# A change to a kernel

A Trainium2 kernel in Tile for eight cores. Each change is traced through the code before it is run; then its result is given, and at the end why.

## The inputs

From the reference program:

~~~python
D_MODEL = 4096
BATCH = 1
SEQ = 256
DEPTH = 1
CHUNK = 64
PLE_DIM = 256
N_Q_HEADS = 32
N_KV_HEADS = 4
GROUP = N_Q_HEADS // N_KV_HEADS
HEAD_DIM = 64
D_ATTN = N_Q_HEADS * HEAD_DIM
D_KV = N_KV_HEADS * HEAD_DIM
WINDOW = 128
WINDOW_CHUNKS = WINDOW // CHUNK
D_CONV = D_MODEL // 2
CONV_WIDTH = 31
N_BRANCHES = 2
RMS_EPS = 1e-6
LN_EPS = 1e-5
D_IN = 3 * D_CONV + 2 * D_ATTN + 2 * D_KV
kernel_name = "hybrid_conformer_conv_swa_sink_block"
_drawn_inputs = setup_float32
def setup_float32(seed: int = 0) -> dict:
    key = jax.random.key(0)
    ks = jax.random.split(key, 19)
    def nrm(k, shape, scale):
        return jax.random.normal(k, shape, jnp.float32) * scale
    return {
        "x": nrm(ks[0], (BATCH, SEQ, D_MODEL), 1.0),
        "p": nrm(ks[1], (DEPTH, BATCH, SEQ, PLE_DIM), 1.0),
        "w_in": nrm(ks[2], (DEPTH, D_MODEL, D_IN), D_MODEL ** -0.5),
        "b_in": nrm(ks[3], (DEPTH, D_IN), 0.02),
        "conv_w": nrm(ks[4], (DEPTH, CONV_WIDTH, D_CONV), CONV_WIDTH ** -0.5),
        "conv_b": nrm(ks[5], (DEPTH, D_CONV), 0.02),
        "conv_ln_g": 1.0 + nrm(ks[6], (DEPTH, D_CONV), 0.02),
        "conv_ln_b": nrm(ks[7], (DEPTH, D_CONV), 0.02),
        "attn_sinks": nrm(ks[8], (DEPTH, N_Q_HEADS), 1.0),
        "w_conv_out": nrm(ks[9], (DEPTH, D_CONV, D_MODEL), D_CONV ** -0.5),
        "w_attn_out": nrm(ks[10], (DEPTH, D_ATTN, D_MODEL), D_ATTN ** -0.5),
        "w_merge": nrm(ks[11], (DEPTH, D_MODEL, N_BRANCHES * D_MODEL), D_MODEL ** -0.5),
        "b_merge": nrm(ks[12], (DEPTH, N_BRANCHES * D_MODEL), 0.02),
        "w_out": nrm(ks[13], (DEPTH, D_MODEL, D_MODEL), D_MODEL ** -0.5),
        "pre_norm_g": 1.0 + nrm(ks[14], (DEPTH, D_MODEL), 0.02),
        "post_norm_g": 1.0 + nrm(ks[15], (DEPTH, D_MODEL), 0.02),
        "w_ple": nrm(ks[16], (DEPTH, PLE_DIM, D_MODEL), PLE_DIM ** -0.5),
        "w_ple_gate": nrm(ks[17], (DEPTH, D_MODEL, D_MODEL), D_MODEL ** -0.5),
        "ple_norm_g": 1.0 + nrm(ks[18], (DEPTH, D_MODEL), 0.02),
    }
def setup_float32(seed=0):
    import zlib
    import numpy as np
    out = dict(_drawn_inputs(seed))
    spreads = {}
    factors = {'conv_ln_g': 15.259,
     'conv_ln_b': 15.903,
     'attn_sinks': 36.86,
     'b_merge': 8.0,
     'pre_norm_g': 2.871,
     'post_norm_g': 14.498,
     'ple_norm_g': 67.256,
     'b_in': 3.68,
     'conv_b': 6.01}
    for name, (base, spread) in spreads.items():
        noise = np.random.default_rng([zlib.crc32(name.encode()), seed]).standard_normal(out[name].shape)
        drawn = base * np.exp(spread * noise) if base else spread * noise
        out[name] = __import__('jax').numpy.asarray(drawn.astype(out[name].dtype))
    for name, factor in factors.items():
        out[name] = (out[name] * factor).astype(out[name].dtype)
    return out
def setup_inputs():
    return {k: jnp.asarray(v).astype(jnp.bfloat16) for k, v in setup_float32(0).items()}
~~~

## The kernel

This version passes the check below.

~~~python
from concourse import mybir
import concourse.bass as bass
from concourse.masks import make_identity
BF = mybir.dt.bfloat16
F32 = mybir.dt.float32
ALU = mybir.AluOpType
ACTF = mybir.ActivationFunctionType
AX = mybir.AxisListType
C8 = ("core_a", "core_b", "hbm")
def input_shard_spec():
    return {
        "conv_w": (None, None, C8),
        "conv_b": (None, C8),
        "conv_ln_g": (None, C8),
        "conv_ln_b": (None, C8),
        "attn_sinks": (None, C8),
        "w_conv_out": (None, None, C8),
        "w_attn_out": (None, None, C8),
        "w_out": (None, None, C8),
        "post_norm_g": (None, C8),
        "w_ple": (None, None, C8),
        "w_ple_gate": (None, None, C8),
        "ple_norm_g": (None, C8),
    }
def kernel(tc, ins, outs):
    with tc.manual_schedule():
        build(tc, ins, outs)
def build(tc, ins, outs):
    nc = tc.nc
    out = outs[0]
    x_in, w_in = ins["x"][0], ins["w_in"][0]
    b_in, w_merge, b_merge = ins["b_in"][0], ins["w_merge"][0], ins["b_merge"][0]
    V, S, P, T = nc.vector, nc.scalar, nc.gpsimd, nc.tensor
    with tc.sbuf_pool(name="cst", bufs=1) as cst, tc.sbuf_pool(name="wp", bufs=8) as wp, \
            tc.sbuf_pool(name="tp", bufs=4) as tp, tc.psum_pool(name="pa", bufs=5) as pa, \
            tc.psum_pool(name="pm", bufs=3) as pm:
        def const(shape, dt, name, tag=""):
            return cst.tile(shape, dt, name=name, tag=tag or name)
        def tmp(shape=(128, 512), dt=F32, name="t", tag="tmp"):
            return tp.tile(list(shape), dt, name=name, tag=tag)
        def acc():
            return pa.tile([128, 512], F32, name="acc", tag="acc")
        def misc(shape=(128, 512), dt=F32):
            return pm.tile(list(shape), dt, name="misc", tag="misc")
        sem_of = {}
        def collective(shared):
            return tc.collective(replica_groups=[list(range(8))], shared_outs=[t[:] for t in shared],
                                 sems=len(shared))
        def bcast_on(cc, dst, src, pat="R p f -> S p R f", sem=None):
            sem = sem_of[id(dst)] if sem is None else sem
            inc = cc.remote_dma_broadcast_einops(dst[:], src[:], remote_sem=sem, repeat=pat)
            cc.wait_inc(sem, inc, acquire=[dst[:]])
        def run(n, body, hooks):
            for i in range(n):
                for f in hooks.get(i, ()):
                    f()
                body(i)
        ld = nc.sync.dma_start
        weight_loads = []
        def ldw(out, in_):
            d = ld(out=out, in_=in_)
            weight_loads.append(d.ins)
            if len(weight_loads) > 4:
                tc.add_manual_dep(d.ins, weight_loads[-5].name,
                                  mybir.DependencyInfo(mybir.DependencyClass.Sync, mybir.DependencyReason.DATA),
                                  reason="bound the queued weight traffic")
        xtag = ["tm00", "tm01", "tm10", "tm11"]
        xt, wA = [None] * 4, [None] * 8
        def load_x(c, eng=nc.sync):
            xt[c] = const([128, 2, 512], BF, f"xt{c}", xtag[c])
            eng.dma_start(out=xt[c][:], in_=x_in[:, 512 * c:512 * c + 512].rearrange("(h p) n -> p h n", p=128))
        def load_wA(c):
            wA[c] = wp.tile([128, 4, 3, 256], BF, name="wA", tag="w")
            for g in range(3):
                ldw(out=wA[c][:, :, g, :],
                   in_=w_in[512 * c:512 * c + 512, bass.ds(pid * 256 + 2048 * g, 256)].rearrange(
                       "(k p) n -> p k n", p=128))
        pg_row = const([18, 128], BF, "pg_row")
        load_x(0, nc.scalar)
        S.dma_start(out=pg_row[0:16, :], in_=ins["pre_norm_g"][0][0:2048].rearrange("(k c) -> k c", c=128))
        pid = nc.partition_id()
        xw = const([128, 2, 256], BF, "xw")
        ld(out=xw[:], in_=x_in[:, bass.ds(pid * 256 + 2048, 256)].rearrange("(h p) n -> p h n", p=128))
        ld(out=pg_row[16:18, :], in_=ins["pre_norm_g"][0][bass.ds(pid * 256 + 2048, 256)].rearrange(
            "(k c) -> k c", c=128))
        load_wA(0)
        sums_y, sums_e = ([const([128, 9, 1], F32, f"sums_{n}{h}") for h in range(2)] for n in "ye")
        for t in (*sums_y, *sums_e):
            V.memset(t[:, 8, :], 4096e-6)
        g_st = const([128, 8, 4], F32, "g_st")
        g_conv = const([128, 8, 2, 256], BF, "g_conv", "r8a")
        g_attn = const([128, 8, 2, 256], BF, "g_attn", "r8b")
        g_m = [const([128, 8, 4, 128], BF, f"g_m{h}", f"gm{h}") for h in range(2)]
        xlo = const([128, 16, 256], BF, "xlo", "x0")
        xhi = const([128, 8, 2, 256], BF, "xhi", "x1")
        g_sx = const([128, 8, 2], F32, "g_sx")
        g_kv = const([128, 8, 128], BF, "g_kv")
        def xg(kt):
            return xlo[:, kt, :] if kt < 16 else xhi[:, (kt - 16) // 2, kt % 2, :]
        g_ys = [sums_y[h][:, 0:8, :] for h in range(2)]
        gx = [const([128, 2, 8, 2, 128], BF, f"g_x1{h}") for h in range(2)]
        g_x1 = [[gx[h][:, q] for q in range(2)] for h in range(2)]
        shared = [xhi, g_sx, g_kv, g_st, g_conv, g_attn, *g_m, *g_ys, *g_x1[0], *g_x1[1]]
        with collective(shared) as cc:
            sem_of.update({id(t): s for t, s in zip(shared, cc.sems)})
            def bcast(dst, src, pat="R p f -> S p R f", cc=cc):
                bcast_on(cc, dst, src, pat)
            ident = const([128, 128], BF, "ident")
            make_identity(nc, ident[:])
            ones = const([128, 128], BF, "ones")
            V.memset(ones[:], 1.0)
            ones1 = const([128, 1], F32, "ones1")
            V.memset(ones1[:], 1.0)
            mhalf = const([128, 4], F32, "mhalf")
            V.memset(mhalf[:], -0.5)
            u = const([128, 2, 288], F32, "u", "s0")
            V.memset(u[:, :, 0:30], 0.0)
            mask = const([128, 128], F32, "mask")
            V.memset(mask[:], 0.0)
            V.memset(mask[0:64, 64:128], -1e30)
            pg_ps = misc([128, 18], BF)
            T.transpose(pg_ps[:], pg_row[:], ident[0:18, 0:18])
            pg = const([128, 18], F32, "pg")
            V.tensor_copy(pg[:], pg_ps[:])
            pxw = misc([128, 2, 256], BF)
            for k in range(2):
                for h in range(2):
                    T.transpose(pxw[:, k, 128 * h:128 * h + 128], xw[:, h, 128 * k:128 * k + 128], ident[:])
            vr = const([80, 128], BF, "vr")
            for g in range(4):
                P.dma_start(out=vr[2 * g:2 * g + 2, :],
                            in_=b_in[bass.ds(pid * 256 + 2048 * g, 256)].rearrange("(j c) -> j c", c=128))
            kvo = (pid >> 1) * 64
            for g in range(2):
                P.dma_start(out=vr[8:9, 64 * g:64 * g + 64], in_=b_in[bass.ds(kvo + 8192 + 256 * g, 64)].unsqueeze(0))
            P.dma_start(out=vr[9:11, :], in_=b_in[bass.ds(pid * 256 + 8704, 256)].rearrange("(j c) -> j c", c=128))
            P.dma_start(out=vr[11:73, :], in_=ins["conv_w"][0].rearrange("t (j c) -> (t j) c", c=128))
            for i, nm in enumerate(("conv_b", "conv_ln_g", "conv_ln_b")):
                P.dma_start(out=vr[73 + 2 * i:75 + 2 * i, :], in_=ins[nm][0].rearrange("(j c) -> j c", c=128))
            sink = const([128, 4], BF, "sink")
            P.dma_start(out=sink[:], in_=ins["attn_sinks"][0].partition_broadcast(128))
            ssq = const([128, 2, 4], F32, "ssq")
            accA = [acc() for _ in range(3)]
            def transposes_x(c):
                px = misc([128, 4, 256], BF)
                for k in range(4):
                    for h in range(2):
                        T.transpose(px[:, k, 128 * h:128 * h + 128], xt[c][:, h, 128 * k:128 * k + 128], ident[:])
                for k in range(4):
                    kt = 4 * c + k
                    V.tensor_scalar(xlo[:, kt, :], px[:, k, :], pg[:, kt:kt + 1], None, ALU.mult)
                for h in range(2):
                    junk = tmp((128, 512), BF, "junk", "junk")
                    S.activation(junk[:], xt[c][:, h, :], ACTF.Square, accum_out=ssq[:, h, c:c + 1])
            vc = const([128, 80], F32, "vc")
            vch = const([128, 80], F32, "vch")
            def vectors():
                vr_ps = misc([128, 80], BF)
                T.transpose(vr_ps[:, 0:79], vr[0:79, :], ident[0:79, 0:79])
                V.tensor_copy(vc[:, 0:79], vr_ps[:, 0:79])
                V.tensor_scalar(vch[:, 0:73], vc[:, 0:73], 0.5, None, ALU.mult)
            def mmA(c, k, g):
                kt = 4 * c + k
                for j in range(2):
                    T.matmul(accA[g][:, 256 * j:256 * j + 256], wA[c][:, k, g, 128 * j:128 * j + 128],
                             xg(kt), start=(kt == 0 and j == 0), stop=(kt == 31),
                             skip_group_check=True)
            xgK = wp.tile([128, 32, 128], BF, name="xgK", tag="w")
            own = (pid & 1) * 128
            def own_tokens(half):
                src = xlo[:] if half == 0 else xhi[:].rearrange("p r k t -> p (r k) t")
                V.tensor_copy(xgK[:, 16 * half:16 * half + 16, :], src[:, :, bass.ds(own, 128)])
            xws = const([128, 2, 256], BF, "xws")
            sxw = const([128, 2], F32, "sxw")
            def send_xw():
                for k in range(2):
                    V.tensor_scalar(xws[:, k, :], pxw[:, k, :], pg[:, 16 + k:17 + k], None, ALU.mult)
                bcast(xhi, xws, "R p k t -> S p R k t")
                for h in range(2):
                    junk = tmp((128, 256), BF, "junk", "junk")
                    S.activation(junk[:], xw[:, h, :], ACTF.Square, accum_out=sxw[:, h:h + 1])
                bcast(g_sx, sxw)
            def rsq(dst, src, scale, eps, n):
                t = tmp((128, n), F32, "rs", "sm")
                V.tensor_scalar(t[:], src, scale, eps, ALU.mult, ALU.add)
                P.tensor_tensor(dst, t[:], mhalf[:, 0:n], ALU.pow)
            def rsq4096(dst, parts):
                t = tmp((128, 1), F32, "rs", "sm")
                V.tensor_reduce(t[:], parts, AX.X, ALU.add)
                P.tensor_tensor(dst, t[:], mhalf[:, 0:1], ALU.pow)
            def rows(cols, n):
                hi = tmp((128, n), BF, "hi", "smb")
                V.tensor_copy(hi[:], cols)
                lo = tmp((128, n), F32, "lo", "sm")
                V.tensor_tensor(lo[:], cols, hi[:], ALU.subtract)
                ps = misc()
                for i in range(n):
                    d = tmp((128, 2, 128), BF, "dg", "dg")
                    V.tensor_scalar(d[:, 0, :], ident[:], cols[:, i:i + 1], None, ALU.mult)
                    V.tensor_scalar(d[:, 1, :], ident[:], lo[:, i:i + 1], None, ALU.mult)
                    T.matmul(ps[:, 128 * i:128 * i + 128], ones[:], d[:, 0, :], start=True, stop=False)
                    T.matmul(ps[:, 128 * i:128 * i + 128], ones[:], d[:, 1, :], start=False, stop=True)
                return ps
            rst = const([128, 2], F32, "rst")
            rbc = const([128, 256], F32, "rbc")
            rbc2 = rbc[:].unsqueeze(1).to_broadcast([128, 2, 256])
            def v2(ap):
                return ap.rearrange("p (j t) -> p j t", j=2)
            hg = const([128, 512], F32, "hg", "s1")
            def rstd():
                ss2 = const([128, 2], F32, "ss2")
                V.tensor_reduce(ss2[:], ssq[:], AX.X, ALU.add)
                ss3 = const([128, 2], F32, "ss3")
                V.tensor_reduce(ss3[:], g_sx[:].rearrange("p r h -> p h r"), AX.X, ALU.add)
                V.tensor_tensor(ss2[:], ss2[:], ss3[:], ALU.add)
                rsq(rst[:], ss2[:], 1.0 / 4096, 1e-6, 2)
            def rstd_rows():
                rps = rows(rst[:], 2)
                S.copy(rbc[:], rps[:, 0:256])
            transposes_x(0)
            load_x(1)
            for c in range(8):
                if c < 7:
                    load_wA(c + 1)
                if c < 2:
                    load_x(c + 2)
                if c < 2:
                    order = [(k, g) for g in range(3) for k in range(4)]
                else:
                    order = [(k, g) for k in range(4) for g in range(3)]
                for i, (k, g) in enumerate(order):
                    if i == 4 and c < 3:
                        transposes_x(c + 1)
                        if c == 0:
                            send_xw()
                    if i == 0 and c == 7:
                        vectors()
                    if i == 8 and c == 7:
                        rstd_rows()
                    mmA(c, k, g)
                if c == 4:
                    own_tokens(0)
                    own_tokens(1)
                    rstd()
            def glu():
                za, zb, zg = tmp(), tmp(), tmp()
                V.tensor_tensor(v2(zb[:]), v2(accA[1][:]), rbc2, ALU.mult)
                V.tensor_tensor(v2(za[:]), v2(accA[0][:]), rbc2, ALU.mult)
                V.tensor_tensor(v2(zg[:]), v2(accA[2][:]), rbc2, ALU.mult)
                tb = tmp()
                for j in range(2):
                    sl = slice(256 * j, 256 * j + 256)
                    S.activation(tb[:, sl], zb[:, sl], ACTF.Tanh, scale=0.5, bias=vch[:, 2 + j:3 + j])
                    V.tensor_scalar(za[:, sl], za[:, sl], vc[:, j:j + 1], None, ALU.add)
                    V.scalar_tensor_tensor(u[:, j, 30:286], tb[:, sl], 1.0, za[:, sl], ALU.add, ALU.mult)
                for j in range(2):
                    sl = slice(256 * j, 256 * j + 256)
                    S.activation(hg[:, sl], zg[:, sl], ACTF.Tanh, scale=0.5, bias=vch[:, 4 + j:5 + j])
                    S.activation(zg[:, sl], zg[:, sl], ACTF.Identity, bias=vc[:, 4 + j:5 + j])
                conv_taps(0, 2)
                V.scalar_tensor_tensor(hg[:], hg[:], 1.0, zg[:], ALU.add, ALU.mult)
                conv_taps(2, 6)
            sel = const([64, 128], BF, "sel")
            V.tensor_copy(sel[:, 0:64], ident[0:64, 0:64])
            V.tensor_copy(sel[:, 64:128], ident[0:64, 0:64])
            qT = const([128, 2, 256], BF, "qT")
            kvT = const([128, 256], BF, "kvT")
            kT = const([128, 256], BF, "kT")
            vb = const([128, 3, 64], BF, "vb")
            pT = [const([128, 2, 2, 128], BF, f"pT{e}") for e in range(2)]
            pbs = [None, None]
            def attn_evac():
                zk = tmp()
                V.tensor_tensor(zk[:, 0:128], accK[:, 0:128], rbc[:, bass.ds(own, 128)], ALU.mult)
                kvh = const([128, 128], BF, "kvh")
                S.activation(kvh[:], zk[:, 0:128], ACTF.Identity, bias=vc[:, 8:9])
                bcast(g_kv, kvh)
                zq = tmp()
                V.tensor_tensor(v2(zq[:]), v2(accQ[:]), rbc2, ALU.mult)
                for j in range(2):
                    S.activation(qT[:, j, :], zq[:, 256 * j:256 * j + 256], ACTF.Identity, bias=vc[:, 6 + j:7 + j])
            def attn_kv():
                V.tensor_copy(kvT[:].rearrange("p (r t) -> p r t", r=2), g_kv[:, bass.ds(pid & 6, 2), :])
                k2p = misc([128, 256])
                T.matmul(k2p[:], sel[:], kvT[0:64, :], start=True, stop=True)
                S.copy(kT[:], k2p[:])
                vp = misc([128, 3, 128], BF)
                for i in range(3):
                    T.transpose(vp[:, i, :], kvT[:, 64 * i:64 * i + 128], ident[:])
                V.tensor_copy(vb[:], vp[:, :, 64:128])
            sc = {}
            def attn_scores():
                sps = []
                for e in range(2):
                    sp = misc([128, 2, 2, 128])
                    pe = slice(64 * e, 64 * e + 64)
                    for pr in range(2):
                        T.matmul(sp[:, 0, pr, :], qT[pe, pr, 0:128], kT[pe, 0:128], start=True, stop=True)
                        for hc in range(2):
                            T.matmul(sp[64 * hc:64 * hc + 64, 1, pr, :], qT[pe, pr, 128 + 64 * hc:192 + 64 * hc],
                                     kT[pe, 64 + 64 * hc:192 + 64 * hc], start=True, stop=True)
                    sps.append(sp)
                mx = const([128, 2, 2, 2], F32, "mx")
                ss = [tmp((128, 2, 128), F32, "ss", "tmp") for _ in range(2)]
                for e in range(2):
                    V.tensor_tensor(ss[e][:], sps[e][:, 0], mask[:].unsqueeze(1).to_broadcast([128, 2, 128]), ALU.add)
                    V.tensor_reduce(mx[:, e, 1, :], sps[e][:, 1], AX.X, ALU.max)
                    V.tensor_reduce(mx[:, e, 0, :], ss[e][:], AX.X, ALU.max)
                sk = const([128, 2, 2, 2], F32, "sk")
                for e in range(2):
                    V.tensor_copy(sk[:, e], sink[:].rearrange("p (r e) -> p e r", e=2)[:, e:e + 1, :].to_broadcast(
                        [128, 2, 2]))
                def flat(t):
                    return t[:].rearrange("p e q r -> p (e q r)")
                m, nm, sd, se, den = (const([128, 2, 2, 2], F32, f"sm_{n}") for n in ("m", "nm", "sd", "se", "den"))
                V.scalar_tensor_tensor(flat(m), flat(mx), 0.125, flat(sk), ALU.mult, ALU.max)
                V.tensor_scalar(flat(nm), flat(m), -1.0, None, ALU.mult)
                V.tensor_tensor(flat(sd), flat(sk), flat(m), ALU.subtract)
                S.activation(flat(se), flat(sd), ACTF.Exp)
                pes = []
                for e in range(2):
                    pe_ = tmp((128, 2, 2, 128), F32, "pe", "tmp")
                    for qt in range(2):
                        for pr in range(2):
                            S.activation(pe_[:, qt, pr, :], ss[e][:, pr, :] if qt == 0 else sps[e][:, 1, pr, :],
                                         ACTF.Exp, scale=0.125, bias=nm[:, e, qt, pr:pr + 1],
                                         accum_out=den[:, e, qt, pr:pr + 1])
                    pes.append(pe_)
                sc.update(den=den, se=se, pes=pes, flat=flat)
            def attn_probs():
                den, se, pes, flat = (sc[n] for n in ("den", "se", "pes", "flat"))
                rd = const([128, 2, 2, 2], F32, "sm_rd")
                V.tensor_tensor(flat(rd), flat(den), flat(se), ALU.add)
                V.reciprocal(flat(rd), flat(rd))
                for e in range(2):
                    pb = const([128, 2, 2, 128], BF, f"pb{e}")
                    V.tensor_tensor(pb[:].rearrange("p q r k -> p (q r) k"), pes[e][:].rearrange("p q r k -> p (q r) k"),
                                    rd[:, e].rearrange("p q r -> p (q r)").unsqueeze(2).to_broadcast([128, 4, 128]),
                                    ALU.mult)
                    pbs[e] = pb
            def attn_pT(e):
                tps = misc([128, 2, 2, 128], BF)
                for qt in range(2):
                    for pr in range(2):
                        T.transpose(tps[:, qt, pr, :], pbs[e][:, qt, pr, :], ident[:])
                S.copy(pT[e][:], tps[:])
            ga = const([128, 512], F32, "ga")
            def attn_gate():
                zz = tmp()
                V.tensor_tensor(v2(zz[:]), v2(accG[:]), rbc2, ALU.mult)
                for j in range(2):
                    sl = slice(256 * j, 256 * j + 256)
                    S.activation(ga[:, sl], zz[:, sl], ACTF.Tanh, scale=0.5, bias=vch[:, 9 + j:10 + j])
                    S.activation(zz[:, sl], zz[:, sl], ACTF.Identity, scale=0.5, bias=vch[:, 9 + j:10 + j])
                conv_taps(14, 16)
                V.scalar_tensor_tensor(ga[:], ga[:], 1.0, zz[:], ALU.add, ALU.mult)
            def attn_pv():
                op = misc([128, 2, 256])
                for e in range(2):
                    pe = slice(64 * e, 64 * e + 64)
                    for pr in range(2):
                        T.matmul(op[pe, pr, 0:128], vb[:, 0, :], pT[e][:, 0, pr, :], start=True, stop=True)
                        for hc in range(2):
                            T.matmul(op[pe, pr, 128 + 64 * hc:192 + 64 * hc], vb[:, 1 + hc, :],
                                     pT[e][:, 1, pr, 64 * hc:64 * hc + 64], start=True, stop=True)
                ato = const([128, 2, 256], BF, "ato")
                V.tensor_tensor(ato[:].rearrange("p j t -> p (j t)"), op[:].rearrange("p j t -> p (j t)"), ga[:],
                                ALU.mult)
                bcast(g_attn, ato, "R p j t -> S p R j t")
            yc = [const([128, 256], F32, f"yc{j}") for j in range(2)]
            def conv_taps(lo, hi):
                for t in range(lo, hi):
                    for j in range(2):
                        if t == 0:
                            V.tensor_scalar(yc[j][:], u[:, j, 0:256], vch[:, 11 + j:12 + j], vc[:, 73 + j:74 + j],
                                            ALU.mult, ALU.add)
                        else:
                            V.scalar_tensor_tensor(yc[j][:], u[:, j, t:t + 256], vch[:, 11 + 2 * t + j:12 + 2 * t + j],
                                                   yc[j][:], ALU.mult, ALU.add)
            ysq = [const([128, 256], F32, f"ysq{j}") for j in range(2)]
            ysum = [const([128, 256], F32, f"ysum{s}") for s in range(2)]
            def conv_squares():
                P.tensor_tensor(ysum[0][:], yc[0][:], yc[1][:], ALU.add)
                for j in range(2):
                    S.activation(ysq[j][:], yc[j][:], ACTF.Square)
                V.tensor_tensor(ysum[1][:], ysq[0][:], ysq[1][:], ALU.add)
            ab = const([128, 4], F32, "ab")
            def conv_stats():
                stp = misc([128, 4])
                for h in range(2):
                    for s in range(2):
                        T.matmul(stp[:, 2 * s + h:2 * s + h + 1], ysum[s][:, 128 * h:128 * h + 128], ones1[:],
                                 start=True, stop=True)
                st = const([128, 4], F32, "st")
                V.tensor_copy(st[:], stp[:])
                bcast(g_st, st)
                st4 = const([128, 4], F32, "st4")
                V.tensor_reduce(st4[:], g_st[:].rearrange("p r f -> p f r"), AX.X, ALU.add)
                mu = const([128, 2], F32, "mu")
                V.tensor_scalar(mu[:], st4[:, 0:2], 1.0 / 2048, None, ALU.mult)
                mu2 = const([128, 2], F32, "mu2")
                V.tensor_tensor(mu2[:], mu[:], mu[:], ALU.mult)
                var = const([128, 2], F32, "var")
                V.scalar_tensor_tensor(var[:], st4[:, 2:4], 1.0 / 2048, mu2[:], ALU.mult, ALU.subtract)
                V.tensor_scalar(var[:], var[:], 0.0, None, ALU.max)
                rsq(ab[:, 0:2], var[:], 1.0, 1e-5, 2)
                V.scalar_tensor_tensor(ab[:, 2:4], mu[:], -1.0, ab[:, 0:2], ALU.mult, ALU.mult)
            def conv_out():
                abps = rows(ab[:], 4)
                cvo = const([128, 2, 256], BF, "cvo")
                t1, yn, th = ([const([128, 256], F32, f"cn{j}{i}") for j in range(2)] for i in range(3))
                for j in range(2):
                    V.tensor_tensor(t1[j][:], yc[j][:], abps[:, 0:256], ALU.mult)
                for j in range(2):
                    V.tensor_tensor(t1[j][:], t1[j][:], abps[:, 256:512], ALU.add)
                    S.activation(yn[j][:], t1[j][:], ACTF.Identity, scale=vc[:, 75 + j:76 + j],
                                 bias=vc[:, 77 + j:78 + j])
                    S.activation(th[j][:], yn[j][:], ACTF.Tanh, scale=0.5)
                for j in range(2):
                    V.scalar_tensor_tensor(th[j][:], th[j][:], 1.0, yn[j][:], ALU.add, ALU.mult)
                    V.scalar_tensor_tensor(cvo[:, j, :], th[j][:], 0.25, hg[:, 256 * j:256 * j + 256],
                                           ALU.mult, ALU.mult)
                bcast(g_conv, cvo, "R p j t -> S p R j t")
            accQ = acc()
            accK = acc()
            wB = [None] * 8
            def load_wB(c):
                wB[c] = wp.tile([128, 4, 384], BF, name="wB", tag="w")
                rs = slice(512 * c, 512 * c + 512)
                ldw(out=wB[c][:, :, 0:256],
                    in_=w_in[rs, bass.ds(pid * 256 + 6144, 256)].rearrange("(k p) n -> p k n", p=128))
                for g in range(2):
                    ld(out=wB[c][:, :, 256 + 64 * g:320 + 64 * g],
                       in_=w_in[rs, bass.ds(kvo + 8192 + 256 * g, 64)].rearrange("(k p) n -> p k n", p=128))
            def b1(kt):
                if kt % 4 == 0:
                    load_wB(kt // 4)
                w, k = wB[kt // 4], kt % 4
                for j in range(2):
                    T.matmul(accQ[:, 256 * j:256 * j + 256], w[:, k, 128 * j:128 * j + 128], xg(kt),
                             start=(kt == 0 and j == 0), stop=(kt == 31), skip_group_check=True)
                T.matmul(accK[:, 0:128], w[:, k, 256:384], xgK[:, kt, :], start=(kt == 0), stop=(kt == 31))
            run(32, b1, {0: [glu]})
            attn_evac()
            conv_taps(6, 13)
            accG = acc()
            wG = [None] * 4
            def b2(kt):
                c, k = kt // 8, kt % 8
                if k == 0:
                    wG[c] = wp.tile([128, 8, 256], BF, name="wG", tag="w")
                    for q in range(2):
                        ldw(out=wG[c][:, 4 * q:4 * q + 4, :],
                            in_=w_in[1024 * c + 512 * q:1024 * c + 512 * q + 512,
                                     bass.ds(pid * 256 + 8704, 256)].rearrange("(k p) n -> p k n", p=128))
                for j in range(2):
                    T.matmul(accG[:, 256 * j:256 * j + 256], wG[c][:, k, 128 * j:128 * j + 128], xg(kt),
                             start=(kt == 0 and j == 0), stop=(kt == 31), skip_group_check=True)
            run(32, b2, {30: [attn_kv]})
            conv_taps(13, 14)
            attn_gate()
            def softmax():
                attn_scores()
                conv_taps(16, 20)
                attn_probs()
                conv_taps(20, 27)
            bm = [const([128, 512], BF, f"bm{g}") for g in range(2)]
            accM = [[acc() for _ in range(2)] for _ in range(2)]
            wM = [None] * 8
            def stage_c(kt):
                c, k = kt // 4, kt % 4
                if k == 0:
                    wM[c] = wp.tile([128, 4, 2, 512], BF, name="wM", tag="w")
                    for q in range(2):
                        for g in range(2):
                            ldw(wM[c][:, 2 * q:2 * q + 2, g, :],
                                w_merge[512 * c + 256 * q:512 * c + 256 * q + 256,
                                        bass.ds(pid * 512 + 4096 * g, 512)].rearrange("(k p) n -> p k n", p=128))
                if kt in (20, 24):
                    g = (kt - 20) // 4
                    ld(out=bm[g][:], in_=b_merge[bass.ds(pid * 512 + 4096 * g, 512)].partition_broadcast(128))
                for h in range(2):
                    for g in range(2):
                        T.matmul(accM[h][g][:], xg(kt)[:, 128 * h:128 * h + 128], wM[c][:, k, g, :],
                                 start=(kt == 0), stop=(kt == 31))
            run(32, stage_c, {2: [softmax], 11: [lambda: attn_pT(0), lambda: attn_pT(1)],
                              14: [attn_pv, lambda: conv_taps(27, 31), conv_squares],
                              20: [conv_stats], 26: [conv_out]})
            tm = [[const([128, 512], F32, f"tm{h}{g}") for g in range(2)] for h in range(2)]
            for h in range(2):
                for g in (1, 0):
                    pre = tmp()
                    V.scalar_tensor_tensor(pre[:], accM[h][g][:], rst[:, h:h + 1], bm[g][:], ALU.mult, ALU.add)
                    S.activation(tm[h][g][:], pre[:], ACTF.Tanh, scale=0.5)
            def load8(src, n, tile):
                tiles = []
                for c in range(n):
                    wt = tile(c)
                    for q in range(4):
                        ldw(wt[:, 2 * q:2 * q + 2, :],
                            src[1024 * c + 256 * q:1024 * c + 256 * q + 256, :].rearrange("(k p) n -> p k n", p=128))
                    tiles.append(wt)
                return tiles
            def ring(c):
                return wp.tile([128, 8, 512], BF, name="wD", tag="w")
            wao = load8(ins["w_attn_out"][0], 2, ring)
            wco = load8(ins["w_conv_out"][0], 2, ring)
            pog = const([128, 512], BF, "pog")
            ld(out=pog[:], in_=ins["post_norm_g"][0].partition_broadcast(128))
            xo = const([128, 2, 512], BF, "xo")
            ld(out=xo[:], in_=x_in[:, bass.ds(pid * 512, 512)].rearrange("(h p) n -> p h n", p=128))
            plg = const([128, 512], BF, "plg")
            ld(out=plg[:], in_=ins["ple_norm_g"][0].partition_broadcast(128))
            pt = const([128, 2, 256], BF, "pt")
            ld(out=pt[:], in_=ins["p"][0, 0].rearrange("(h p) n -> p h n", p=128))
            wpl = const([128, 2, 512], BF, "wpl")
            ld(out=wpl[:], in_=ins["w_ple"][0].rearrange("(k p) n -> p k n", p=128))
            wo = load8(ins["w_out"][0], 4, ring)
            wgx = [const([128, 8, 512], BF, f"wgx{c}", f"x{c}") for c in range(2)]
            wg = load8(ins["w_ple_gate"][0], 4, lambda c: ring(c) if c < 2 else wgx[c - 2])
            mbs = [None, None]
            def m_transposes(h):
                mp = misc([128, 4, 128], BF)
                for j in range(4):
                    T.transpose(mp[:, j, :], mbs[h][:, 128 * j:128 * j + 128], ident[:])
                ms = const([128, 4, 128], BF, f"ms{h}")
                S.activation(ms[:], mp[:], ACTF.Copy, scale=0.5)
                bcast(g_m[h], ms, "R p j t -> S p R j t")
            for h in range(2):
                aA = acc()
                hs = slice(128 * h, 128 * h + 128)
                def d1(kt):
                    T.matmul(aA[:], g_attn[:, kt // 2, kt % 2, hs], wao[kt // 8][:, kt % 8, :],
                             start=(kt == 0), stop=(kt == 15))
                run(16, d1, {8: [lambda: m_transposes(0)]} if h == 1 else {})
                t2 = tmp()
                V.scalar_tensor_tensor(t2[:], tm[h][1][:], 1.0, aA[:], ALU.add, ALU.mult)
                aC = acc()
                for kt in range(16):
                    T.matmul(aC[:], g_conv[:, kt // 2, kt % 2, hs], wco[kt // 8][:, kt % 8, :],
                             start=(kt == 0), stop=(kt == 15))
                t1 = tmp()
                V.scalar_tensor_tensor(t1[:], tm[h][0][:], 1.0, aC[:], ALU.add, ALU.mult)
                mbs[h] = tmp((128, 512), BF, "mb", "junk")
                V.tensor_tensor(mbs[h][:], t1[:], t2[:], ALU.add)
            x1 = [None, None]
            aY = [None, None]
            def stage_e(h, hooks):
                aY[h] = acc()
                def e1(kt):
                    T.matmul(aY[h][:], g_m[h][:, kt // 4, kt % 4, :], wo[kt // 8][:, kt % 8, :],
                             start=(kt == 0), stop=(kt == 31))
                run(32, e1, hooks)
            stage_e(0, {8: [lambda: m_transposes(1)]})
            xbs = [None, None]
            for g in (pog, plg):
                P.tensor_scalar(g[:], g[:], 64.0, None, ALU.mult)
            yrs = [None, None]
            ygs = [None, None]
            def x1_norm(h):
                ys = const([128, 1], F32, f"ys{h}")
                junk = tmp((128, 512), BF, "junk", "junk")
                S.activation(junk[:], aY[h][:], ACTF.Square, accum_out=ys[:])
                bcast_on(cc, g_ys[h], ys)
                yg = tmp()
                V.tensor_tensor(yg[:], aY[h][:], pog[:], ALU.mult)
                yr = const([128, 1], F32, f"yr{h}")
                rsq4096(yr[:], sums_y[h][:].rearrange("p r o -> p (r o)"))
                xb = tmp((128, 512), BF, "xb", "junk")
                for q in range(2):
                    sl = slice(256 * q, 256 * q + 256)
                    V.scalar_tensor_tensor(xb[:, sl], yg[:, sl], yr[:], xo[:, h, sl], ALU.mult, ALU.add)
                xbs[h], yrs[h], ygs[h] = xb, yr, yg
            def x1_send(h):
                for q in range(2):
                    xps = misc([128, 2, 128], BF)
                    for j in range(2):
                        T.transpose(xps[:, j, :], xbs[h][:, 256 * q + 128 * j:256 * q + 128 * j + 128], ident[:])
                    xs = const([128, 2, 128], BF, f"xs{h}{q}")
                    S.copy(xs[:], xps[:])
                    bcast_on(cc, g_x1[h][q], xs, "R p j t -> S p R j t")
                x1[h] = const([128, 512], F32, f"x1f{h}", f"s{h}")
                V.scalar_tensor_tensor(x1[h][:], ygs[h][:], yrs[h][:], xo[:, h, :], ALU.mult, ALU.add)
            pTT = const([128, 2, 256], BF, "pTT")
            def ple_transposes():
                ppt = misc([128, 2, 256], BF)
                for k in range(2):
                    for h in range(2):
                        T.transpose(ppt[:, k, 128 * h:128 * h + 128], pt[:, h, 128 * k:128 * k + 128], ident[:])
                S.copy(pTT[:], ppt[:])
            x1_norm(0)
            stage_e(1, {17: [lambda: x1_send(0)], 24: [ple_transposes]})
            x1_norm(1)
            ple = [None, None]
            def ple_half(h):
                pps = misc()
                for k in range(2):
                    T.matmul(pps[:], pTT[:, k, 128 * h:128 * h + 128], wpl[:, k, :], start=(k == 0), stop=(k == 1))
                ple[h] = const([128, 512], F32, f"pl{h}")
                S.activation(ple[h][:], pps[:], ACTF.Copy, scale=0.5)
            korder = [(r, q, j) for q in range(2) for r in range(8) for j in range(2)]
            aF = [None, None]
            def stage_f(h, hooks):
                aF[h] = acc()
                def f1(i):
                    r, q, j = korder[i]
                    kt = 4 * r + 2 * q + j
                    T.matmul(aF[h][:], g_x1[h][q][:, r, j, :], wg[kt // 8][:, kt % 8, :],
                             start=(i == 0), stop=(i == 31))
                run(32, f1, hooks)
            ple_half(0)
            ple_half(1)
            stage_f(0, {17: [lambda: x1_send(1)]})
        g_es = [sums_e[h][:, 0:8, :] for h in range(2)]
        g_ob = [const([128, 8, 512], BF, f"g_ob{h}", f"gm{h}") for h in range(2)]
        shared = [*g_es, *g_ob]
        with collective(shared) as cc:
            sem_of.update({id(t): s for t, s in zip(shared, cc.sems)})
            def finish(h):
                th = tmp()
                S.activation(th[:], aF[h][:], ACTF.Tanh, scale=0.5)
                e = tmp()
                V.scalar_tensor_tensor(e[:], th[:], 1.0, ple[h][:], ALU.add, ALU.mult)
                es = const([128, 1], F32, f"es{h}")
                junk = tmp((128, 512), BF, "junk", "junk")
                S.activation(junk[:], e[:], ACTF.Square, accum_out=es[:])
                bcast_on(cc, g_es[h], es)
                eg = tmp()
                V.tensor_tensor(eg[:], e[:], plg[:], ALU.mult)
                er = const([128, 1], F32, f"er{h}")
                rsq4096(er[:], sums_e[h][:].rearrange("p r o -> p (r o)"))
                ob = const([128, 512], BF, f"ob{h}")
                V.scalar_tensor_tensor(ob[:], eg[:], er[:], x1[h][:], ALU.mult, ALU.add)
                bcast_on(cc, g_ob[h], ob)
                ld(out=out[0, 128 * h:128 * h + 128, :].rearrange("p (r f) -> p r f", r=8), in_=g_ob[h][:])
            finish(0)
            stage_f(1, {})
            finish(1)
~~~

## The check

Each version is built for the chip and then run in the instruction-level simulator with its race detector on. The run must end, and the outputs must be finite and agree with the reference within bounds. A version can fail by a data race, a semaphore race, a deadlock, NaN or inf, wrong values, a read of memory that it has not written, or a refusal by the build. The simulator fills memory that was never written with NaN and refuses most reads of bytes that still belong to an earlier tile. Tile gives a tile its slot at its first write; tiles of one tag take their slots in the order in which the code first writes them, while other ready work may be reordered; a deadlock over slots is found when the kernel is built. The race detector takes semaphore waits and drains, with what follows from them, as order. Queue order serves between TensorE's matmuls and transposes, except in the row-tile case below; on another engine it does not order a compute instruction's write after an earlier compute instruction's read, whatever the distance. It also counts as data races, when nothing orders them, two engines on one PSUM bank and 32-partition quadrant, reads included; two matmuls from different row tiles of one tiling mode into one bank and quadrant; and two Pool instructions in which different Q7 cores both read or both write the same 16 partitions, the cores being counted from each operand's start partition. A wait on an engine's compute instruction covers its earlier compute instructions. Most reads of SBUF or PSUM bytes last written under another tensor's name are refused, padding included.

## Change 1, to the kernel above

~~~diff
--- before.py
+++ after.py
@@ -1,6 +1,7 @@
 from concourse import mybir
 import concourse.bass as bass
 from concourse.masks import make_identity
+from concourse.replica_groups import get_cc_xor_peer_info
 BF = mybir.dt.bfloat16
 F32 = mybir.dt.float32
 ALU = mybir.AluOpType
@@ -600,39 +601,70 @@
                 S.activation(ple[h][:], pps[:], ACTF.Copy, scale=0.5)
             korder = [(r, q, j) for q in range(2) for r in range(8) for j in range(2)]
             aF = [None, None]
-            def stage_f(h, hooks):
-                aF[h] = acc()
+            def stage_f(h, cols, hooks):
+                t = acc()
+                n = cols.stop - cols.start
                 def f1(i):
                     r, q, j = korder[i]
                     kt = 4 * r + 2 * q + j
-                    T.matmul(aF[h][:], g_x1[h][q][:, r, j, :], wg[kt // 8][:, kt % 8, :],
+                    T.matmul(t[:, 0:n], g_x1[h][q][:, r, j, :], wg[kt // 8][:, kt % 8, cols],
                              start=(i == 0), stop=(i == 31))
                 run(32, f1, hooks)
+                return t
             ple_half(0)
             ple_half(1)
-            stage_f(0, {17: [lambda: x1_send(1)]})
+            aF[0] = stage_f(0, slice(0, 512), {17: [lambda: x1_send(1)]})
         g_es = [sums_e[h][:, 0:8, :] for h in range(2)]
-        g_ob = [const([128, 8, 512], BF, f"g_ob{h}", f"gm{h}") for h in range(2)]
-        shared = [*g_es, *g_ob]
+        g_ob = [const([128, 2, 8, 256], BF, f"g_ob{h}", f"gm{h}") for h in range(2)]
+        pieces = [[g_ob[h][:, q] for q in range(2)] for h in range(2)]
+        shared = [*g_es, *pieces[0], *pieces[1]]
         with collective(shared) as cc:
             sem_of.update({id(t): s for t, s in zip(shared, cc.sems)})
-            def finish(h):
-                th = tmp()
-                S.activation(th[:], aF[h][:], ACTF.Tanh, scale=0.5)
-                e = tmp()
-                V.scalar_tensor_tensor(e[:], th[:], 1.0, ple[h][:], ALU.add, ALU.mult)
-                es = const([128, 1], F32, f"es{h}")
+            eg = [const([128, 512], F32, f"eg{h}") for h in range(2)]
+            es = [const([128, 2], F32, f"es{h}") for h in range(2)]
+            def gate_piece(h, t, cols, i):
+                n = cols.stop - cols.start
+                th, e = tmp(), tmp()
+                S.activation(th[:, 0:n], t[:, 0:n], ACTF.Tanh, scale=0.5)
+                V.scalar_tensor_tensor(e[:, 0:n], th[:, 0:n], 1.0, ple[h][:, cols], ALU.add, ALU.mult)
                 junk = tmp((128, 512), BF, "junk", "junk")
-                S.activation(junk[:], e[:], ACTF.Square, accum_out=es[:])
-                bcast_on(cc, g_es[h], es)
-                eg = tmp()
-                V.tensor_tensor(eg[:], e[:], plg[:], ALU.mult)
+                S.activation(junk[:, 0:n], e[:, 0:n], ACTF.Square, accum_out=es[h][:, i:i + 1])
+                return e
+            def send_out(h):
                 er = const([128, 1], F32, f"er{h}")
                 rsq4096(er[:], sums_e[h][:].rearrange("p r o -> p (r o)"))
-                ob = const([128, 512], BF, f"ob{h}")
-                V.scalar_tensor_tensor(ob[:], eg[:], er[:], x1[h][:], ALU.mult, ALU.add)
-                bcast_on(cc, g_ob[h], ob)
-                ld(out=out[0, 128 * h:128 * h + 128, :].rearrange("p (r f) -> p r f", r=8), in_=g_ob[h][:])
-            finish(0)
-            stage_f(1, {})
-            finish(1)
+                ob = [const([128, 256], BF, f"ob{h}{q}") for q in range(2)]
+                for q in range(2):
+                    sl = slice(256 * q, 256 * q + 256)
+                    V.scalar_tensor_tensor(ob[q][:], eg[h][:, sl], er[:], x1[h][:, sl], ALU.mult, ALU.add)
+                for arm in tc.SwitchCoreId([mybir.EngineType.Pool], n=256):
+                    rank = arm.logical % 8
+                    to = get_cc_xor_peer_info(arm.logical, rank, node_id_4=arm.node_id_4)
+                    for q in range(2):
+                        cc.remote_dma(pieces[h][q][:, rank, :], ob[q][:], remote_sem=sem_of[id(pieces[h][q])],
+                                      pid=to.peer_pid, routing_id=to.peer_routing_id,
+                                      dma_engine_mask=to.peer_dma_mask)
+                    if rank == 0:
+                        chip = [arm.logical + r for r in range(8)]
+                        inc = sum(get_cc_xor_peer_info(c, r, node_id_4=arm.node_id_4).peer_dma_mask.bit_count()
+                                  for r, c in enumerate(chip))
+                        for q in range(2):
+                            cc.wait_inc(sem_of[id(pieces[h][q])], inc, acquire=[pieces[h][q]])
+                for q in range(2):
+                    ld(out=out[0, 128 * h:128 * h + 128, :].rearrange("p (r f) -> p r f", r=8)[
+                        :, :, 256 * q:256 * q + 256], in_=pieces[h][q])
+            full, left, right = slice(0, 512), slice(0, 384), slice(384, 512)
+            e = gate_piece(0, aF[0], full, 0)
+            bcast_on(cc, g_es[0], es[0][:, 0:1])
+            V.tensor_tensor(eg[0][:], e[:], plg[:], ALU.mult)
+            send_out(0)
+            aL = stage_f(1, left, {})
+            e = gate_piece(1, aL, left, 0)
+            V.tensor_tensor(eg[1][:, left], e[:, 0:384], plg[:, left], ALU.mult)
+            aR = stage_f(1, right, {})
+            e = gate_piece(1, aR, right, 1)
+            est = const([128, 1], F32, "est")
+            V.tensor_tensor(est[:], es[1][:, 0:1], es[1][:, 1:2], ALU.add)
+            bcast_on(cc, g_es[1], est)
+            V.tensor_tensor(eg[1][:, right], e[:, 0:128], plg[:, right], ALU.mult)
+            send_out(1)
~~~

### Trace

1. The diff, in order.
 - Import of `get_cc_xor_peer_info`: no buffer.
 - `stage_f(h, cols, hooks)`: a local `acc()` tile, written in columns 0:n. `aF[1]` becomes `aL` (384 columns) and `aR` (128 columns), both of tag `acc`.
 - `g_ob[h]` becomes [128, 2, 8, 256] under tag `gm{h}`. The four `pieces` [128, 8, 256] each get a semaphore.
 - New cst tiles `eg0`, `eg1` [128, 512] F32. `es{h}` becomes [128, 2]. New `est` [128, 1].
 - `gate_piece`: two `tmp` tiles and one `junk` tile per call.
 - `send_out`: `ob{h}{q}` [128, 256], a Pool `SwitchCoreId` with `remote_dma` and a `wait_inc` in rank 0's arms, then two stores of `out`.
 - Tail order: half 0, then half 1's left columns, then its right columns.

2. PSUM and matmul operands. Is a 384-column output legal? It takes 384*4 = 1536 bytes of a 2048-byte bank, and 128 columns take 512. `wg[kt // 8][:, kt % 8, cols]` is [128, 384] or [128, 128], within 512 moving columns. Trip i=0 has r=q=j=0, kt=0, start set. Trip 16 has q=1, r=0, j=0, kt=2. Trip 31 has r=7, q=1, j=1, kt=31, stop set. Each column group runs all 32 terms into its own tile. The `acc` sequence at the end is aY0, aY1, aF0, aL, aR over five slots, and each earlier tenant has readers that finish.

3. Gate arithmetic. For the right piece, `th[:, 0:128]` meets `ple[1][:, 384:512]`, `eg[1][:, right]` gets `e[:, 0:128] * plg[:, 384:512]`, and `es[1][:, 1:2]` gets the squares. `est` adds columns 0 and 1, both written by `accum_out`. Half 0 writes and sends only column 0. Do the operands suit their engines? The Tanh reads PSUM on ScalarE, the rest is VectorE in SBUF, and the `pow` on Pool reads SBUF. These values are sound.

4. Slots of `tmp`. Each gate call takes two of four; `e` of half 1's left piece is read by `V.tensor_tensor(eg[1][:, left], ...)` before the right piece's tiles are needed. No cycle forms here.

5. SBUF space. Were the new `eg` tiles formerly in cst? No: `eg = tmp()` used the rotating tag, which stays at four slots, so 2 * 2048 bytes are new. The total per partition is added up with each tile rounded to 32 bytes.
 - Tags tm00..tm11 8192; pg_row 256; xw 1024; four sums 256; g_st 128; r8a and r8b 16384; gm0 and gm1 16384; x0 and x1 16384; g_sx 64; g_kv 2048; gx 16384. Sum 77504.
 - ident 256, ones 256, ones1 and mhalf 64, s0 2304, mask 512, pg 96, vr 256, sink and ssq 64, vc and vch 640, xws 1024, sxw and rst 64, rbc 1024, s1 2048, ss2 and ss3 64. Sum 8672, running 86176.
 - sel 256, qT 1024, kvT and kT 1024, vb 384, pT 2048, kvh 256, eight softmax tiles 256, pb 2048, ga 2048, ato 1024. Sum 10368, running 96544.
 - yc, ysq, ysum 6144; six small statistics 192; cvo 1024; six `cn` tiles 6144. Running 110048.
 - bm 2048, pog 1024, xo 2048, plg 1024, pt 1024, wpl 2048, ms 2048, ys and yr 128, xs 2048, pTT 1024, ple 4096, es and er 128, ob 2048. Sum 20736, running 130784.
 - wp: eight slots of 8192 = 65536, running 196320.
 - tp: tmp 8192, junk 4096, sm 128, smb 128, dg 2048 = 14592. Before the change: 210912.

6. Against the limit. The Trainium skill's SBUF page gives trn2 224 KiB active per partition less 16 KiB of DMA-descriptor scratch, about 208 KiB = 212992 bytes. The passing code leaves 2080. The change adds 4096 for `eg0` and `eg1` and 32 for `est`; `es` stays within its 32 bytes, and `ob` keeps 1024 per half. The new total is 215040, over by 2048. Can rounding explain the excess? The small tiles' rounding totals under 1 KiB, so the raw sum is over too. Can a tag absorb `eg`? `const([128, 512], F32, f"eg{h}")` passes no tag, so `tag or name` gives each its own slot in a pool with `bufs=1`. The pools all open in one `with` and stay open to the end. The allocation does not fit.

7. Remote sends. For core 8c+r, `get_cc_xor_peer_info(arm.logical, rank)` appears by its name to name core 8c+r xor r = 8c, so all eight cores send to rank 0. For rank 0's wait, `inc` sums the mask bits of the eight senders; whether one mask bit is one increment is in unprinted code.

8. Who writes `pieces` on ranks 1 to 7? Under that reading, no sender addresses them. The store `ld(out=out[...], in_=pieces[h][q])` stands outside the switch, so every core runs it. On rank 3, for example, tag `gm0` still carries `g_m0`'s bytes, while the read goes under `g_ob0`. The old broadcast filled all eight cores. This is a read of another tile's bytes, should the kernel reach the simulator.

9. Other waits. Pool on rank 0 blocks in `send_out(0)` until all pieces arrive; the other ranks send without that wait, so no cycle appears. Every piece has its own semaphore, and `g_es` keeps its broadcast wait.

10. Weighing. Two faults stand: the cst growth past about 208 KiB, met at the build, and the unwritten `pieces` read on ranks 1 to 7, met in simulation. The space fault comes first. The stated limit is approximate, so some doubt remains about it. The forecast is that the build refuses the kernel for lack of SBUF space.

Verdict before the run: the build refuses it (chance of passing: 17 in 100).

### Result

The version was refused by the build.

~~~text
ValueError: Not enough space for pool "tp" with 14.25 kb per partition, max_allocated=0 in MemoryType.SB. There was 12.09375 kb per partition left
Pool allocated at kernel.py:44
~~~

## Trying a fix

Steps 5 and 6 found it: `eg0` and `eg1` add 4096 bytes to `cst`, so pool "tp" needs 14.25 kb where 12.09375 are left, 2208 bytes short. A repair can reuse dead slots; tags `tm00` and `tm10` hold exactly 2048 bytes each, last read in stage D.

~~~diff
--- before.py
+++ after.py
@@ -621,5 +621,5 @@
         with collective(shared) as cc:
             sem_of.update({id(t): s for t, s in zip(shared, cc.sems)})
-            eg = [const([128, 512], F32, f"eg{h}") for h in range(2)]
+            eg = [const([128, 512], F32, f"eg{h}", f"tm{h}0") for h in range(2)]
             es = [const([128, 2], F32, f"es{h}") for h in range(2)]
             def gate_piece(h, t, cols, i):
~~~

The two tags give back 4096 bytes against a shortage of 2208, so 1888 stay free and the build should place every pool. `tm[0][0]` and `tm[1][0]` are read before any gate piece, so no slot cycle forms. What the space fault hid now counts: by step 8 the pieces may reach rank 0 alone while all eight cores store them, and a refused read of `g_ob` is the likelier outcome. Chance of passing: 20 in 100.

The patched version read memory that it had not written, or went out of bounds.

~~~text
concourse.bass_interp.WorkerFailure: Worker process crashed during simulation: 2 (exit code 1), 3 (exit code 1), 4 (exit code 1), 5 (exit code 1), 6 (exit code 1), 7 (exit code 1), 8 (exit code 1)
Worker 2 raised RuntimeError: Attempt to read data for sbuf tensor g_ob0_1557 (id: 203) accessed memory that's potentially conflicting with
- g_m0_140 (line 39, id: 17)
(The other workers' errors are in this exception's `raised`, and on stderr.)
~~~

### A second try, on top of the first

The first fault is gone: the build passed, and the fault it hid now shows, the one step 8 found. Seven workers, 2 to 8, crash; worker 2 reads `g_ob0` over bytes of `g_m0`, the earlier tile of tag `gm0`. Likely each sender's xor with its own rank names rank 0, so worker 1 alone receives. The `wait_inc` in rank 0's arms only declares a count, and the join pads the other arms to it, so the store after the switch runs on ranks 1 to 7 with nothing delivered. Every core needs both pieces, since every core stores `out`. Moving the stores into rank 0's arms would leave seven cores without output. `bcast_on` delivers each piece to all eight cores and declares the matching count on the piece's own semaphore.

~~~diff
--- before.py
+++ after.py
@@ -638,17 +638,6 @@
                     sl = slice(256 * q, 256 * q + 256)
                     V.scalar_tensor_tensor(ob[q][:], eg[h][:, sl], er[:], x1[h][:, sl], ALU.mult, ALU.add)
-                for arm in tc.SwitchCoreId([mybir.EngineType.Pool], n=256):
-                    rank = arm.logical % 8
-                    to = get_cc_xor_peer_info(arm.logical, rank, node_id_4=arm.node_id_4)
-                    for q in range(2):
-                        cc.remote_dma(pieces[h][q][:, rank, :], ob[q][:], remote_sem=sem_of[id(pieces[h][q])],
-                                      pid=to.peer_pid, routing_id=to.peer_routing_id,
-                                      dma_engine_mask=to.peer_dma_mask)
-                    if rank == 0:
-                        chip = [arm.logical + r for r in range(8)]
-                        inc = sum(get_cc_xor_peer_info(c, r, node_id_4=arm.node_id_4).peer_dma_mask.bit_count()
-                                  for r, c in enumerate(chip))
-                        for q in range(2):
-                            cc.wait_inc(sem_of[id(pieces[h][q])], inc, acquire=[pieces[h][q]])
+                for q in range(2):
+                    bcast_on(cc, pieces[h][q], ob[q])
                 for q in range(2):
                     ld(out=out[0, 128 * h:128 * h + 128, :].rearrange("p (r f) -> p r f", r=8)[
~~~

Each core now receives all eight slots of every piece before its store reads them, so no byte of `g_m0` or `g_m1` remains under the read. The form matches the passing `g_x1` sends: a slice of a shared tile as destination, one semaphore per piece, 16 increments each. The column split and the half stores stay. SBUF use is unchanged. What remains is a third fault in the split gate or in the partial `es` source. Chance of passing: 86 in 100.

The patched version passed the check.

The build and the simulator both accept the patched version; it was not run on a chip. The patch cures both faults: `eg` shares finished slots, and every core gets the pieces it stores. It gives up the gather to rank 0, and the import of `get_cc_xor_peer_info` is left unused. Storing `out` only where the pieces arrive would be another place to mend, if the other seven cores need no output; no run tested the broadcast hunk alone.

## Why change 1 failed

The rule on space is the pool's: in a `bufs=1` pool each distinct tag takes its own slot, and `tag or name` turns a missing tag into the tile's name, here a new one for each `eg` tile. Before the change `eg = tmp()` rotated through slots that stay in `tp`, which did not grow. With `est`, `cst` gained 4128 bytes, so the earlier version had 1920 to spare.

The second fault's rule is that a declared count is no delivery: it makes this core's later reads wait, but only a send addressed to this core writes its buffer. Before the change the broadcast of `g_ob` wrote all eight cores, so the store could stand in code that every core runs.

On a chip. The build refuses this version, so no program exists and nothing reaches a chip.

The trace in hindsight. The forecast was right. Steps 5 and 6 decided it: untagged `eg` tiles in a `bufs=1` pool outgrow the space left.
Step 6 is off by 160 bytes. "leaves 2080" should be 1920, and "over by 2048" should be 2208. The listed tiles re-add to its 210912, so the 160 lie outside the printed tiles or in the "about 208 KiB" limit. The message settles step 10's doubt whether the kernel fits, but it does not print the limit.
Step 9, "Pool on rank 0 blocks in `send_out(0)`", is false: the `cc.wait_inc` here executes nothing and holds no engine; later accesses to the acquired pieces wait.
Step 3's "the rest is VectorE in SBUF" is false in part: the Square that fills `es` is `S.activation`, on ScalarE; this changes nothing in the verdict.
Step 7 guessed the peer from a name, and the first try's run agrees with the guess. Step 8's second fault showed there, once the space was found: seven of the eight workers crashed, and the message prints worker 2's refused read. It was gone in the patched version.

To carry over. When a change turns rotating temporaries into named tiles of a `bufs=1` pool, add up the pools in bytes, since a kernel this close to the limit had 1920 bytes to spare and two 2048-byte tiles broke it. Check whether the new tiles can carry the tag of a tile that is already finished. When a broadcast becomes a send to one core, check that no other core still reads the buffer.
